# A change to a kernel

A Trainium2 kernel in raw Bass for eight cores. Each change is traced through the code before it is run; then its result is given, and at the end why.

## The reference

~~~python
import jax, jax.numpy as jnp
from jax import lax
import numpy as np
D_MODEL = 1024
BATCH = 8
SEQ = 2048
DEPTH = 1
DEC_BATCH = 16
DEC_SEQ = 64
PAST_LEN = 1024
CHUNK = 64
N_HEADS = 16
HEAD_DIM = 64
ATTN_DIM = N_HEADS * HEAD_DIM
CONV_DIM = 1024
CONV_WIDTH = 3
D_FF = 2816
Q_BLOCK = 128
N_MOD = 9
EPS = 1e-6
OFF_Q = 0
OFF_K = OFF_Q + ATTN_DIM
OFF_V = OFF_K + ATTN_DIM
OFF_F = OFF_V + ATTN_DIM
OFF_B = OFF_F + N_HEADS
OFF_C = OFF_B + CONV_DIM
OFF_X = OFF_C + CONV_DIM
OFF_GA = OFF_X + CONV_DIM
OFF_GC = OFF_GA + ATTN_DIM
IN_COLS = OFF_GC + CONV_DIM
MIX_DIM = ATTN_DIM
kernel_name = "fox_shortconv_macaron_adaln_stream"
def rmsnorm(x, g):
    xf = x.astype(jnp.float32)
    y = xf * lax.rsqrt(jnp.mean(xf * xf, axis=-1, keepdims=True) + EPS)
    return (y * g.astype(jnp.float32)).astype(x.dtype)
def modulate(h, shift, scale):
    return h * (1 + scale[:, None, :]) + shift[:, None, :]
def swiglu(h, w_in, w_out):
    a, b = jnp.split(h @ w_in, 2, axis=-1)
    return (jax.nn.silu(a) * b) @ w_out
def fox_attention(q, k, v, logf, past_k, past_v, past_logf):
    B, H, T, _ = q.shape
    P = past_k.shape[2]
    k_all = jnp.concatenate([past_k.astype(k.dtype), k], axis=2)
    v_all = jnp.concatenate([past_v.astype(v.dtype), v], axis=2)
    F = jnp.cumsum(jnp.concatenate([past_logf.astype(jnp.float32), logf], axis=-1), axis=-1)
    k_pos = jnp.arange(P + T)
    q_pos = P + jnp.arange(T)
    Fq = F[..., P:]
    scale = HEAD_DIM ** -0.5
    def attend(args):
        qb, Fqb, qpb = args
        s = jnp.einsum('bhqd,bhkd->bhqk', qb, k_all, preferred_element_type=jnp.float32) * scale
        s = s + (Fqb[..., :, None] - F[..., None, :])
        s = jnp.where(k_pos[None, :] <= qpb[:, None], s, -jnp.inf)
        p = jax.nn.softmax(s, axis=-1)
        return jnp.einsum('bhqk,bhkd->bhqd', p.astype(v_all.dtype), v_all)
    if T <= Q_BLOCK:
        return attend((q, Fq, q_pos))
    nb = T // Q_BLOCK
    qb = q.reshape(B, H, nb, Q_BLOCK, HEAD_DIM).transpose(2, 0, 1, 3, 4)
    Fqb = Fq.reshape(B, H, nb, Q_BLOCK).transpose(2, 0, 1, 3)
    qpb = q_pos.reshape(nb, Q_BLOCK)
    o = lax.map(attend, (qb, Fqb, qpb))
    return o.transpose(1, 2, 0, 3, 4).reshape(B, H, T, HEAD_DIM)
def short_conv(u, past_u, w):
    T = u.shape[1]
    up = jnp.concatenate([past_u.astype(u.dtype), u], axis=1)
    y = w[0] * up[:, 0:T]
    for j in range(1, CONV_WIDTH):
        y = y + w[j] * up[:, j:j + T]
    return y, up[:, -(CONV_WIDTH - 1):]
def encoder_layer(x, c, past_k, past_v, past_logf, past_u,
                  w_ada, b_ada, g_ffn1, w_ffn1_in, w_ffn1_out, g_mix, w_in, b_f,
                  conv_w, w_out, g_ffn2, w_ffn2_in, w_ffn2_out):
    B, T, _ = x.shape
    mod = jax.nn.silu(c) @ w_ada + b_ada
    sh1, sc1, gt1, sh2, sc2, gt2, sh3, sc3, gt3 = jnp.split(mod, N_MOD, axis=-1)
    h = modulate(rmsnorm(x, g_ffn1), sh1, sc1)
    x = x + 0.5 * gt1[:, None, :] * swiglu(h, w_ffn1_in, w_ffn1_out)
    h = modulate(rmsnorm(x, g_mix), sh2, sc2)
    z = h @ w_in
    def heads(a):
        return a.reshape(B, T, N_HEADS, HEAD_DIM).transpose(0, 2, 1, 3)
    q = heads(z[..., OFF_Q:OFF_K])
    k = heads(z[..., OFF_K:OFF_V])
    v = heads(z[..., OFF_V:OFF_F])
    logf = jax.nn.log_sigmoid((z[..., OFF_F:OFF_B] + b_f).astype(jnp.float32)).transpose(0, 2, 1)
    o_attn = fox_attention(q, k, v, logf, past_k, past_v, past_logf)
    o_attn = o_attn.transpose(0, 2, 1, 3).reshape(B, T, ATTN_DIM)
    u = z[..., OFF_C:OFF_X] * z[..., OFF_X:OFF_GA]
    conv_y, new_u = short_conv(u, past_u, conv_w)
    o_conv = z[..., OFF_B:OFF_C] * conv_y
    m = (jax.nn.sigmoid(z[..., OFF_GA:OFF_GC]) * o_attn
         + jax.nn.sigmoid(z[..., OFF_GC:IN_COLS]) * o_conv)
    x = x + gt2[:, None, :] * (m @ w_out)
    h = modulate(rmsnorm(x, g_ffn2), sh3, sc3)
    x = x + 0.5 * gt3[:, None, :] * swiglu(h, w_ffn2_in, w_ffn2_out)
    return x, k, v, logf, new_u
def setup_inputs(seed: int = 0) -> dict:
    key = jax.random.key(seed)
    ks = jax.random.split(key, 24)
    f32 = jnp.float32
    nrm = lambda k, s, sc: jax.random.normal(k, s, f32) * sc
    gain = lambda k, s: 1.0 + 0.05 * jax.random.normal(k, s, f32)
    return {
        "x_prompt": nrm(ks[0], (BATCH, SEQ, D_MODEL), 1.0),
        "x_sample": nrm(ks[1], (DEC_BATCH, DEC_SEQ, D_MODEL), 1.0),
        "cache_k": nrm(ks[2], (DEPTH, DEC_BATCH, N_HEADS, PAST_LEN, HEAD_DIM), 1.0),
        "cache_v": nrm(ks[3], (DEPTH, DEC_BATCH, N_HEADS, PAST_LEN, HEAD_DIM), 1.0),
        "cache_logf": jax.nn.log_sigmoid(2.5 + jax.random.normal(ks[4], (DEPTH, DEC_BATCH, N_HEADS, PAST_LEN), f32)),
        "state_conv": nrm(ks[5], (DEPTH, DEC_BATCH, CONV_WIDTH - 1, CONV_DIM), 1.0),
        "c_prompt": nrm(ks[6], (BATCH, D_MODEL), 1.0),
        "c_sample": nrm(ks[7], (DEC_BATCH, D_MODEL), 1.0),
        "w_ada": nrm(ks[8], (DEPTH, D_MODEL, N_MOD * D_MODEL), D_MODEL ** -0.5),
        "b_ada": nrm(ks[9], (DEPTH, N_MOD * D_MODEL), 0.02),
        "g_ffn1": gain(ks[10], (DEPTH, D_MODEL)),
        "w_ffn1_in": nrm(ks[11], (DEPTH, D_MODEL, 2 * D_FF), D_MODEL ** -0.5),
        "w_ffn1_out": nrm(ks[12], (DEPTH, D_FF, D_MODEL), D_FF ** -0.5),
        "g_mix": gain(ks[13], (DEPTH, D_MODEL)),
        "w_in": nrm(ks[14], (DEPTH, D_MODEL, IN_COLS), D_MODEL ** -0.5),
        "b_f": jax.random.uniform(ks[15], (DEPTH, N_HEADS), f32, 1.0, 4.0),
        "conv_w": nrm(ks[16], (DEPTH, CONV_WIDTH, CONV_DIM), CONV_WIDTH ** -0.5),
        "w_out": nrm(ks[17], (DEPTH, MIX_DIM, D_MODEL), MIX_DIM ** -0.5),
        "g_ffn2": gain(ks[18], (DEPTH, D_MODEL)),
        "w_ffn2_in": nrm(ks[19], (DEPTH, D_MODEL, 2 * D_FF), D_MODEL ** -0.5),
        "w_ffn2_out": nrm(ks[20], (DEPTH, D_FF, D_MODEL), D_FF ** -0.5),
        "g_final": gain(ks[21], (D_MODEL,)),
    }
def reference(x_prompt, x_sample, cache_k, cache_v, cache_logf, state_conv, c_prompt, c_sample,
              w_ada, b_ada, g_ffn1, w_ffn1_in, w_ffn1_out, g_mix, w_in, b_f, conv_w, w_out,
              g_ffn2, w_ffn2_in, w_ffn2_out, g_final):
    Bp = x_prompt.shape[0]
    empty_kv = jnp.zeros((Bp, N_HEADS, 0, HEAD_DIM), x_prompt.dtype)
    empty_f = jnp.zeros((Bp, N_HEADS, 0), jnp.float32)
    zero_u = jnp.zeros((Bp, CONV_WIDTH - 1, CONV_DIM), x_prompt.dtype)
    xp, xs = x_prompt, x_sample
    kp, vp, fp, up, ksm, vsm, fsm, usm = [], [], [], [], [], [], [], []
    for l in range(DEPTH):
        w = (w_ada[l], b_ada[l], g_ffn1[l], w_ffn1_in[l], w_ffn1_out[l], g_mix[l], w_in[l], b_f[l],
             conv_w[l], w_out[l], g_ffn2[l], w_ffn2_in[l], w_ffn2_out[l])
        xp, k_, v_, f_, u_ = encoder_layer(xp, c_prompt, empty_kv, empty_kv, empty_f, zero_u, *w)
        kp.append(k_); vp.append(v_); fp.append(f_); up.append(u_)
        xs, k_, v_, f_, u_ = encoder_layer(xs, c_sample, cache_k[l], cache_v[l], cache_logf[l],
                                           state_conv[l], *w)
        ksm.append(k_); vsm.append(v_); fsm.append(f_); usm.append(u_)
    y_prompt = rmsnorm(xp, g_final)
    y_sample = rmsnorm(xs, g_final)
    return (y_prompt, y_sample,
            jnp.stack(kp), jnp.stack(vp), jnp.stack(fp), jnp.stack(up),
            jnp.stack(ksm), jnp.stack(vsm), jnp.stack(fsm), jnp.stack(usm))
~~~

## The kernel

This version passes the check below. Parts that the changes do not touch are left out, as marked.

~~~python
import struct
import numpy as np
import concourse.bass as bass
import concourse.mybir as mybir
from concourse.bass_utils import run_bass_kernel_spmd
from contextlib import ExitStack
F32 = mybir.dt.float32
BF16 = mybir.dt.bfloat16
AF = mybir.ActivationFunctionType
ALU = mybir.AluOpType
NCORES = 8
D = 1024
NT = 2176
NPR = 2048
# ... lines 15 to 29 left out
MASKVAL = -30000.0
NSLOT = 8
def bfpair(v):
    hi = struct.unpack("<I", struct.pack("<f", v))[0] >> 16
    return struct.unpack("<f", struct.pack("<I", hi << 16 | hi))[0]
# ... lines 35 to 45 left out
    def mark(self, key):
        self.count += self.step
        self.value[key] = self.count
        return self.h, self.step
# ... lines 50 to 56 left out
    def wait_ge(self, sig, key):
        if self.dry:
            return
        v = sig.at(key)
        if self.met.get(sig.name, 0) < v:
            self.met[sig.name] = v
            self.e.wait_ge(sig.h, v)
# ... lines 64 to 73 left out
        self.add = add
# ... lines 75 to 94 left out
def make_plan():
    plan = []
    def add(k, **kw):
        kw["k"] = k
        plan.append(kw)
# ... lines 100 to 168 left out
        bank = nbank[tb] = stat_bank()
# ... lines 170 to 185 left out
    def pop_mods(m):
        for _ in range(m):
            if modq:
                modq.pop(0)()
# ... lines 190 to 201 left out
    def out_phase(ph, nk, norm=None, p=None, after_x=None, order=ALL):
# ... lines 203 to 208 left out
        for tb in order:
            for mo in range(8):
                bank = cnt["out"] % 4
                cnt["out"] += 1
                add("out", ph=ph, tb=tb, mo=mo, bank=bank, free=list(emptied[bank]))
# ... lines 214 to 254 left out
    def ada_slice(q):
        bank = (4, 5, 6, 4)[q]
        add("ada_slice", q=q, bank=bank, free=list(emptied[bank]))
        emptied[bank] = [("dve", ("ada_slice", q))]
    def first_mm(q):
        for k in (2 * q, 2 * q + 1):
            add("first", i=k)
# ... lines 262 to 277 left out
    many = lambda what, lo, hi: [(what, k) for k in range(lo, hi)]
# ... lines 279 to 303 left out
    def ada_kind(kind):
        bank = stat_bank()
        add("ada", kind=kind, bank=bank, free=list(emptied[bank]))
# ... lines 307 to 322 left out
    rot = {"s": 0, "o": 0, "p": 0, "pt": 0, "stg": 0, "stx": 0, "ob": 0}
# ... lines 324 to 330 left out
    def later(n, fn):
        due.append((gs[0] + n, fn))
    def tick():
        gs[0] += 1
        i = 0
        while i < len(due):
            if due[i][0] <= gs[0]:
                due.pop(i)[1]()
            else:
                i += 1
    def flush():
        while due:
# ... lines 343 to 355 left out
    def proj_units(w, c, g, half, tb, evict, mark=None, last=False):
        box = {}
        cost = 4 * TBS[tb][1] / 512.0
        def u1():
            box["b"] = nxt_of("p", p_banks)
            add("proj", w=w, c=c, g=g, half=half, tb=tb, part=0, bank=box["b"], free=list(emptied[box["b"]]))
        def u2():
            add("proj", w=w, c=c, g=g, half=half, tb=tb, part=1, bank=box["b"], free=[])
            if last:
                ring.done(("in", c, g), ("proj", w, c, tb))
            held.add(box["b"])
            later(1, lambda: (evict(box["b"]), held.discard(box["b"])))
# ... lines 368 to 376 left out
    def v_units(c, tg, last=False):
        tiles = list(range(tg * 4, min(17, tg * 4 + 4)))
        box = {}
        def evict():
            b = box["b"]
# ... lines 382 to 384 left out
        def fin():
            if last:
                ring.done(("in", c, 0), ("vp", c, tg))
            held.add(box["b"])
            later(1, lambda: (evict(), held.discard(box["b"])))
        def u1():
            box["b"] = nxt_of("p", p_banks)
            add("vproj", c=c, tg=tg, tiles=tiles[0:2], bank=box["b"], free=list(emptied[box["b"]]),
                end=len(tiles) <= 2)
            if len(tiles) <= 2:
                fin()
        def u2():
            add("vproj", c=c, tg=tg, tiles=tiles[2:], bank=box["b"], free=[], end=True)
# ... lines 398 to 417 left out
    def conv_units(c):
        units = []
        for tb in range(5):
# ... lines 421 to 430 left out
            def ev_g(b, tb=tb):
                add("cg_out", c=c, tb=tb, bank=b, first=(c, tb) not in attn_done,
# ... lines 433 to 437 left out
            units += proj_units("x", c, 2, 1, tb, ev_x, last=lst)
            units += proj_units("b", c, 3, 1, tb, ev_b)
            units += proj_units("g", c, 3, 0, tb, ev_g, last=lst)
        return units
    def kv_units(c):
        units = []
        for tb in range(5):
            units += k_units(c, tb)
# ... lines 446 to 451 stand in the diff
    def new_step(c):
        n = step_no["n"]
        step_no["n"] += 1
        last_step[c] = n
        return n
    ob_after = {}
    def ob_next():
        x_ = rot["ob"] % 2
        rot["ob"] += 1
        return x_
    def exp_of(n, st, **kw):
        t = st["pt"] = rot["pt"] % 4
        rot["pt"] += 1
        add("exp", n=n, pt=t, bank=st["b"], after=pt_after.get(t), **kw)
        emptied[st["b"]] = [("act", ("exp", n))]
    def prompt_steps(c, qb, hh, obx):
        nt_ = 4 * qb + 4
        steps = []
        box = {}
        for i in range(nt_):
            lo = max(i - 4 * qb, 0) * 128
            st = {}
            def S(i=i, lo=lo, st=st):
                n = st["n"] = new_step(c)
# ... lines 476 to 489 stand in the diff
                        obx["x"] = ob_next()
                    x_ = obx["x"]
                    add("fin", c=c, qb=qb, hh=hh, n=st["n"], bank=box["o"], ob=x_, after=ob_after.get(x_))
                    emptied[box["o"]] = [("dve", ("fin", c, qb, hh))]
                    if hh == 1:
                        later(3, lambda: transpose_out(c, qb, x_, 4))
            steps.append(((512 - lo) / 512.0 + 0.25, S, E, V))
        return steps
    def sample_steps(c, s, obx):
        steps = []
        box = {}
        for part in range(3):
            st = {}
            def S(part=part, st=st):
                n = st["n"] = new_step(c)
                st["b"] = nxt_of("s", S_BANKS)
                add("SS", n=n, c=c, s=s, part=part, bank=st["b"], free=list(emptied[st["b"]]))
                last_sample[c] = n
            def E(part=part, st=st):
                exp_of(st["n"], st, lo=0, hi=512 if part < 2 else 128)
            def V(part=part, st=st):
                if part == 0:
                    box["o"] = nxt_of("o", O_BANKS)
                    box["free"] = list(emptied[box["o"]])
                add("SV", n=st["n"], c=c, s=s, part=part, pt=st["pt"], bank=box["o"],
                    free=box["free"] if part == 0 else [])
                pt_after[st["pt"]] = ("V", st["n"])
                if part == 2:
                    if s == 0:
                        obx["x"] = ob_next()
                    x_ = obx["x"]
                    add("sfin", c=c, s=s, n=st["n"], bank=box["o"], ob=x_, after=ob_after.get(x_))
                    emptied[box["o"]] = [("dve", ("sfin", c, s))]
                    if s == 1:
                        later(5, lambda: transpose_out(c, 4, x_, 1))
            steps.append((1.0 if part < 2 else 0.4, S, E, V))
        return steps
    def transpose_out(c, tb, x_, nt_):
        b = nxt_of("p", p_banks)
        add("tr", c=c, tb=tb, ob=x_, nt=nt_, bank=b, free=list(emptied[b]))
        ob_after[x_] = ("tr", c, tb)
        held.add(b)
        later(1, lambda: (gate_out(c, tb, b), held.discard(b)))
    def gate_out(c, tb, b):
        while ("ga", c, tb) not in marks:
            side_one()
        assert (c, tb) in ga_evicted, (c, tb)
        add("gate_out", c=c, tb=tb, bank=b, first=(c, tb) not in conv_done)
# ... lines 538 to 540 left out
    def side_one():
        cost, fn = side_q.pop(0)
# ... lines 543 to 559 left out
    def f_block(tb):
        bank = nxt_of("p", p_banks)
        add("f", tb=tb, bank=bank, free=list(emptied[bank]))
# ... lines 563 to 610 left out
    for c in range(8):
        xb = {}
        for qb in range(4):
            obx = {}
            for hh in range(2):
                all_steps += [(c,) + s_ for s_ in prompt_steps(c, qb, hh, obx)]
            if qb == 0:
                for s in range(2):
                    all_steps += [(c,) + s_ for s_ in sample_steps(c, s, xb)]
                all_steps.append((c, 0.0, None, None, lambda c=c: (cache_loads(c + 1) if c < 7 else None)))
# ... lines 621 to 642 left out
    for n in range(-LA, N):
        if n >= 0:
            c = all_steps[n][0]
            if c != ncur:
                while side_q:
# ... lines 648 to 657 left out
        if m_ < N:
            c2, w2, S_, E_, V_ = all_steps[m_]
            if m_ > 0 and all_steps[m_ - 1][0] != c2:
                while side_q:
                    tick()
                    side_one()
                tick()
            if S_ is not None:
                S_()
                E_()
        if n < 0:
            continue
        c, w, S_, E_, V_ = all_steps[n]
        done_w += w
# ... lines 672 to 680 stand in the diff
    flush()
    add("conv_state")
    for tb in (2, 3, 4):
        add("x_back", tb=tb, after=last_step[7])
    ring.done("kc", ("V", last_sample[7]))
    out_phase(2, 8, norm=lambda tb, i: n_mod(2, tb, i), p=2, order=MID)
    for q in range(4):
        ring.done(("wout", q), ("out", 2, 3, 7))
# ... lines 689 to 710 left out
def build_program():
# ... lines 712 to 743 left out
    with ExitStack() as ctx:
# ... lines 745 to 748 left out
        RG = sb("RG", [128, 11 * NT], BF16)
# ... lines 750 to 757 left out
        ident_bf = sb("ident_bf", [128, 128], BF16)
        maskneg = sb("maskneg", [128, 128], BF16)
# ... lines 760 to 773 left out
        PB = [ctx.enter_context(nc.psum_tensor("pb%d" % i, [128, 512], F32)) for i in range(8)]
# ... lines 775 to 793 left out
        CH = 16384
        q_aug = [rxb(0, 2 * NT).rearrange("p (h t) -> p h t", h=2),
                 rxb(2 * CH, 2 * NT).rearrange("p (h t) -> p h t", h=2)]
        v_ext = [rxb(8704, 17 * 132).rearrange("p (i h d) -> p i h d", i=17, h=2),
                 rxb(2 * CH + 8704, 17 * 132).rearrange("p (i h d) -> p i h d", i=17, h=2)]
        k_aug = [rxb(CH, 2 * NT).rearrange("p (h t) -> p h t", h=2),
# ... lines 800 to 813 left out
        PT = [RG[:, 8 * NT + i * 512:8 * NT + (i + 1) * 512] for i in range(4)]
# ... lines 815 to 866 left out
        pe_done = sem("pe_done")
        act_done = sem("act_done")
        dve_done = sem("dve_done")
        pool_done = sem("pool_done")
# ... lines 871 to 891 left out
        signals = [pe_done, act_done, dve_done, pool_done, c_in, const_in, wf_in, fcd_out, lf_out, row_first, row_rest,
                   kc_in, vst_in, y_out, cv_out, *slot_in, *ada_in, *x_in, *lfc_in, *x_spilled, *fd_out,
                   *row_in, *kcrow_in, *stg_out.values()]
        def tensor_program(pe):
            mm = pe.e.matmul
            def bank_free(t):
                for who, key in t["free"]:
# ... lines 899 to 903 left out
            for t in plan:
                k = t["k"]
                if k == "stat":
                    p, tb, b = t["p"], t["tb"], t["bank"]
                    n = TBS[tb][1]
                    pe.wait_ge(pool_done, "ones")
                    bank_free(t)
                    if t["summed"]:
                        pe.wait_ge(pool_done, ("add", p, tb, 7))
                        ins = mm(PB[b][:, 0:n], lhsT=ones_bf[:], rhs=SQS[tb % 2][:, 0:n], start=True, stop=True)
                    else:
# ... lines 915 to 919 left out
                        for i in range(8):
                            ins = mm(PB[b][:, 0:n], lhsT=ones_bf[:], rhs=SQB[i][:, 0:n], start=i == 0, stop=i == 7)
                    ins.then_inc(*pe_done.mark(("stat", p, tb)))
                elif k == "ada_slice":
# ... lines 924 to 927 left out
                    for i_, kind in enumerate((1, 0)):
                        v = ada_early(kind, q).rearrange("p (j k n) -> p j k n", j=2, k=8)
                        for j2 in range(2):
                            o = i_ * 6 + j2 * 3
                            for i in range(8):
                                ins = mm(PB[b][:, o:o + 3], lhsT=v[:, j2, i, :], rhs=CSB[:, i * 3:i * 3 + 3],
                                         start=i == 0, stop=i == 7)
                    ins.then_inc(*pe_done.mark(("ada_slice", q)))
                elif k == "ada":
                    kind, b = t["kind"], t["bank"]
                    bank_free(t)
                    for q in range(4):
# ... lines 940 to 942 left out
                        for j2 in range(2):
                            jj = 2 * q + j2
                            for i in range(8):
                                ins = mm(PB[b][:, jj * 3:jj * 3 + 3], lhsT=v[:, j2, i, :],
                                         rhs=CSB[:, i * 3:i * 3 + 3], start=i == 0, stop=i == 7)
                    ins.then_inc(*pe_done.mark(("ada", kind)))
                elif k == "first":
# ... lines 950 to 953 left out
                    for j in range(2):
                        v = wtile(("w1i", j))
                        for a in range(2):
                            ins = mm(PB[2 * a + j][:, 0:512], lhsT=v[:, a, i, :], rhs=H[:, i, 0:512],
                                     start=i == 0, stop=i == 7)
                    ins.then_inc(*pe_done.mark(("first", i)))
                elif k == "ffn":
# ... lines 961 to 965 left out
                    for a, b, free in ((0, n_ % 2, t["free_a"]), (1, 2 + n_ % 2, t["free_b"])):
                        for who, key in free:
                            pe.wait_ge(done[who], key)
                        for i in range(8):
                            ins = mm(PB[b][:, 0:n], lhsT=v[:, a, i, :], rhs=H[:, i, t0:t0 + n],
                                     start=i == 0, stop=i == 7)
                        ins.then_inc(*pe_done.mark(("ffab"[0:2] + "ab"[a], n_)))
                elif k == "out":
# ... lines 974 to 985 left out
                    for q in range(nk):
                        o = (q % 2) * 1024 + mo * 128
                        ins = mm(PB[b][:, 0:n], lhsT=WS[slot_of[tiles[q // 2]]][:, o:o + 128],
                                 rhs=src[:, q, t0:t0 + n], start=q == 0, stop=q == nk - 1)
                    ins.then_inc(*pe_done.mark(("out", ph, tb, mo)))
                elif k == "proj":
# ... lines 992 to 997 left out
                    for i in range(4 * t["part"], 4 * t["part"] + 4):
                        ins = mm(PB[b][:, 0:n], lhsT=v[:, t["half"], i, :], rhs=H[:, i, t0:t0 + n],
# ... lines 1000 to 1002 left out
                elif k == "vproj":
# ... lines 1004 to 1008 left out
                    for ti in t["tiles"]:
                        qi = ti - tg * 4
                        for i in range(8):
                            ins = mm(PB[b][:, qi * 128:(qi + 1) * 128], lhsT=H[:, i, ti * 128:(ti + 1) * 128],
                                     rhs=v[:, 1, i, :], start=i == 0, stop=i == 7)
                    if t["end"]:
                        ins.then_inc(*pe_done.mark(("vp", c, tg)))
                elif k == "f":
# ... lines 1017 to 1021 left out
                    for i in range(8):
                        ins = mm(PB[b][0:16, 0:n], lhsT=wfv[:, i, :], rhs=H[:, i, t0:t0 + n],
                                 start=i == 0, stop=i == 7)
                    ins.then_inc(*pe_done.mark(("f", tb)))
                elif k == "S":
                    c, qb, hh, i, lo, b = t["c"], t["qb"], t["hh"], t["i"], t["lo"], t["bank"]
                    st = c % 2
                    q0 = qb * 512
                    pe.wait_ge(dve_done, ("k", c, i // 4))
                    if c == 0:
                        pe.wait_ge(act_done, ("q", c, qb))
                        pe.wait_ge(row_first, "k")
                        if qb > 0:
                            pe.wait_ge(row_rest, "k")
                    else:
# ... lines 1037 to 1058 stand in the diff
                    qc = NPR + SQ * s
                    if c == 0:
                        pe.wait_ge(act_done, ("q", c, 4))
                        pe.wait_ge(row_rest, "k")
                    else:
                        pe.wait_ge(dve_done, ("q", c, 4))
                        pe.wait_ge(row_in[c % 2], ("k", c))
                    bank_free(t)
                    if part < 2:
                        pe.wait_ge(kc_in, c)
                        pe.wait_ge(kcrow_in[s], c)
                        for i in range(4):
                            for hh in range(2):
                                o = (i * 2 + hh) * 64
                                ins = mm(PB[b][:, o:o + 64],
                                         lhsT=kc_aug[0:68, s, hh, (part * 4 + i) * 128:(part * 4 + i + 1) * 128],
                                         rhs=qa[0:68, hh, qc:qc + SQ], start=True, stop=True)
                    else:
                        pe.wait_ge(dve_done, ("k", c, 4))
                        for hh in range(2):
                            mm(PB[b][:, hh * 64:(hh + 1) * 64], lhsT=ka[0:68, hh, NPR:NPR + 128],
                               rhs=qa[0:68, hh, qc:qc + SQ], start=hh == 0, stop=False, skip_group_check=True)
                        ins = mm(PB[b][:, 0:128], lhsT=ident_bf[:], rhs=mask2[:, s * 128:(s + 1) * 128],
                                 start=False, stop=True, skip_group_check=True)
                    ins.then_inc(*pe_done.mark(("S", t["n"])))
                elif k == "SV":
                    c, s, part, b = t["c"], t["s"], t["part"], t["bank"]
                    bank_free(t)
                    if part < 2:
                        pe.wait_ge(dve_done, ("vc", c))
                        pe.wait_ge(act_done, ("exp", t["n"]))
                        for i in range(4):
                            ins = mm(PB[b][:, 0:132], lhsT=PT[t["pt"]][:, i * 128:(i + 1) * 128],
                                     rhs=vc_ext[:, s, part * 4 + i, :, :].rearrange("p h d -> p (h d)"),
                                     start=part == 0 and i == 0, stop=False)
                    else:
                        pe.wait_ge(dve_done, ("v", c, 4))
                        pe.wait_ge(act_done, ("exp", t["n"]))
                        ins = mm(PB[b][:, 0:132], lhsT=PT[t["pt"]][:, 0:128],
                                 rhs=v_ext[c % 2][:, 16, :, :].rearrange("p h d -> p (h d)"), start=False, stop=True)
                    ins.then_inc(*pe_done.mark(("V", t["n"])))
                elif k == "tr":
# ... lines 1101 to 1104 left out
                    for j in range(t["nt"]):
                        ins = pe.e.transpose(pv[:, j * 128:(j + 1) * 128], OB[t["ob"]][:, j, :], ident_bf[:])
                    ins.then_inc(*pe_done.mark(("tr", c, tb)))
        def scalar_program(act):
            actv = act.e.activation
            for t in plan:
# ... lines 1111 to 1114 left out
                elif k == "sq":
# ... lines 1116 to 1125 left out
                    if t["sqf"] is not None:
                        act.wait_ge(pool_done, t["sqf"])
                    actv(out=SQB[i][:, 0:n], in_=xt(i, tb), func=AF.Square).then_inc(*act_done.mark(("sq", p, tb, i)))
                elif k == "sum":
# ... lines 1130 to 1132 left out
                    if t["after"] is not None:
                        act.wait_ge(pool_done, t["after"])
# ... lines 1135 to 1145 left out
                elif k == "mod":
# ... lines 1147 to 1149 left out
                    for (lo, ln_, seq_) in segs(tb):
                        ins = actv(out=H[:, i, t0 + lo:t0 + lo + ln_], in_=TW[t["t"]][:, lo:lo + ln_], func=AF.Identity,
                                   bias=mod_ap(SH_OF[p], i, seq_), scale=1.0)
                    ins.then_inc(*act_done.mark(("mod", p, tb, i)))
                elif k == "first_out":
                    act.wait_ge(pe_done, ("first", 7))
# ... lines 1156 to 1177 left out
                elif k == "q_out":
# ... lines 1179 to 1184 left out
                    for hh in range(2):
                        ins = actv(out=q_aug[c % 2][0:64, hh, t0:t0 + n], in_=PB[b][hh * 64:(hh + 1) * 64, 0:n],
# ... lines 1187 to 1228 left out
                elif k == "exp":
                    lo, hi = t["lo"], t["hi"]
# ... lines 1231 to 1233 left out
                    actv(out=PT[t["pt"]][:, lo:hi], in_=PB[t["bank"]][:, lo:hi], func=AF.Exp).then_inc(
                        *act_done.mark(("exp", t["n"])))
        def vector_program(dve):
            v = dve.e
            def own(key):
                dve.wait_ge(dve_done, key)
            for t in plan:
# ... lines 1241 to 1264 left out
                elif k == "ada":
# ... lines 1266 to 1268 left out
                    ins = v.tensor_tensor(out=MOD[:, sl24], in0=PB[b][:, 0:24], in1=BADA[:, sl24], op=ALU.add)
                    if kind in ADA_OF:
# ... lines 1271 to 1273 left out
                        ins = v.scalar_tensor_tensor(
# ... lines 1275 to 1283 left out
                elif k == "mod":
                    p, tb, i, b = t["p"], t["tb"], t["i"], t["bank"]
                    x_ = xt(i, tb)
# ... lines 1287 to 1294 left out
                    for (lo, ln_, seq_) in segs(tb):
                        ins = v.scalar_tensor_tensor(
                            out=TW[t["t"]][:, lo:lo + ln_], in0=x_[:, lo:lo + ln_], scalar=der_ap(A_OF[p], i, seq_),
                            in1=PB[b][:, lo:lo + ln_], op0=ALU.mult, op1=ALU.mult)
# ... lines 1299 to 1318 left out
                elif k == "csum":
# ... lines 1320 to 1324 left out
                    if s == 1:
                        dve.wait_ge(pool_done, ("csplit", 0, hf))
# ... lines 1327 to 1332 left out
                elif k == "resid":
                    ph, tb, mo, b = t["ph"], t["tb"], t["mo"], t["bank"]
                    x_ = xt(mo, tb)
# ... lines 1336 to 1345 left out
                    for (lo, ln_, seq_) in segs(tb):
                        ins = v.scalar_tensor_tensor(
# ... lines 1348 to 1351 left out
                elif k == "final":
                    tb, i, b = t["tb"], t["i"], t["bank"]
                    n = TBS[tb][1]
                    x_ = xt(i, tb)
# ... lines 1356 to 1360 left out
                elif k == "k_out":
# ... lines 1362 to 1370 left out
                    for hh in range(2):
                        ins = v.tensor_copy(out=k_aug[c % 2][0:64, hh, t0:t0 + n],
                                            in_=PB[b][hh * 64:(hh + 1) * 64, 0:n])
                    ins.then_inc(*dve_done.mark(("k", c, tb)))
                elif k == "v_out":
# ... lines 1376 to 1379 left out
                    v.tensor_copy(
                        out=v_ext[c % 2][:, tb * 4:tb * 4 + nt_, :, 0:64],
                        in_=PB[b][:, 0:nt_ * 128].rearrange("p (i h d) -> p i h d", i=nt_, h=2)).then_inc(
                        *dve_done.mark(("v", c, tb)))
                elif k == "q_out":
# ... lines 1385 to 1389 left out
                    if c == 1:
                        dve.wait_ge(pool_done, ("f_split", 4))
                    for hh in range(2):
                        ins = v.tensor_scalar(
                            out=q_aug[c % 2][0:64, hh, t0:t0 + n], in0=PB[b][hh * 64:(hh + 1) * 64, 0:n],
                            scalar1=0.125, scalar2=None, op0=ALU.mult)
                    ins.then_inc(*dve_done.mark(("q", c, tb)))
                elif k == "cx_out":
                    c, tb, b = t["c"], t["tb"], t["bank"]
                    t0, n = TBS[tb]
                    if tb == 0:
                        dve.wait_ge(const_in, "conv")
                        if c == 0:
                            dve.wait_ge(pool_done, ("f_split", 4))
                            dve.wait_ge(pool_done, "u_pad")
# ... lines 1405 to 1433 left out
                elif k == "cb_out":
# ... lines 1435 to 1438 left out
                    if tb < 4:
                        ins = v.tensor_tensor(out=T_M[:, 0:n], in0=PB[b][:, 0:n], in1=T_CY[:, 0:n], op=ALU.mult)
                    else:
                        ins = v.tensor_tensor(
# ... lines 1443 to 1446 left out
                elif k == "cg_out":
# ... lines 1448 to 1455 left out
                    if t["first"]:
# ... lines 1457 to 1467 left out
                elif k == "gate_out":
# ... lines 1469 to 1477 left out
                    if t["first"]:
# ... lines 1479 to 1489 left out
                elif k == "fin":
                    c, qb, hh, b = t["c"], t["qb"], t["hh"], t["bank"]
                    ov = PB[b][:, 0:264].rearrange("p (j d) -> p j d", j=4)
                    rr = (qb + hh) % 2
                    rc = REC[:, rr * 4:rr * 4 + 4]
                    dve.wait_ge(pe_done, ("V", t["n"]))
                    v.reciprocal(out=rc, in_=ov[:, :, 64]).then_inc(*dve_done.mark(("rec", c, qb, hh)))
                    if hh == 0:
                        dve.wait_ge(x_spilled[2], 0)
                        dve.wait_ge(pool_done, ("f_split", 4))
                        if t["after"] is not None:
                            dve.wait_ge(pe_done, t["after"])
                    own(("rec", c, qb, hh))
                    v.tensor_tensor(out=OB[t["ob"]][:, :, hh * 64:(hh + 1) * 64], in0=ov[:, :, 0:64],
                                    in1=rc.unsqueeze(2).to_broadcast([128, 4, 64]), op=ALU.mult).then_inc(
                        *dve_done.mark(("fin", c, qb, hh)))
                elif k == "sfin":
                    c, s, b = t["c"], t["s"], t["bank"]
                    rc = REC[:, s * 4:s * 4 + 2]
                    dve.wait_ge(pe_done, ("V", t["n"]))
# ... lines 1510 to 1551 left out
                elif k == "vc_out":
                    c = t["c"]
                    dve.wait_ge(vst_in, c)
                    dve.wait_ge(pool_done, "vc_rows")
                    if t["after"] is not None:
                        dve.wait_ge(pe_done, ("V", t["after"]))
                    v.tensor_copy(out=vc_ext[:, :, :, :, 0:64], in_=VST).then_inc(*dve_done.mark(("vc", c)))
        def gpsimd_program(pool):
            g = pool.e
            last = [None]
            def own():
                if last[0] is not None:
                    pool.wait_ge(pool_done, last[0])
            def end(ins, key):
                ins.then_inc(*pool_done.mark(key))
                last[0] = key
            def split(src, rest, parts, n, key):
                own()
                end(g.tensor_copy(out=parts[:, 0, 0:n], in_=src), (*key, 0))
                own()
                end(g.tensor_tensor(out=rest[:, 0:n], in0=src, in1=parts[:, 0, 0:n], op=ALU.subtract), (*key, 1))
                own()
                end(g.tensor_copy(out=parts[:, 1, 0:n], in_=rest[:, 0:n]), (*key, 2))
                own()
                end(g.tensor_tensor(out=parts[:, 2, 0:n], in0=rest[:, 0:n], in1=parts[:, 1, 0:n],
                                    op=ALU.subtract), key)
            for t in plan:
# ... lines 1579 to 1593 left out
                elif k == "consts":
                    end(g.memset(ones_bf[:], 1.0), "ones")
                    own()
                    end(g.memset(zer_bf[:], 0.0), "zer")
                    own()
                    end(g.affine_select(out=ident_bf[:], in_=zer_bf[:], pattern=[[-1, 128]], compare_op=ALU.not_equal,
                                        fill=1.0, base=0, channel_multiplier=1), "ident")
                    own()
                    end(g.affine_select(out=maskneg[:], in_=zer_bf[:], pattern=[[1, 128]], compare_op=ALU.is_ge,
                                        fill=MASKVAL, base=0, channel_multiplier=-1), "maskneg")
                    for hh in range(2):
# ... lines 1605 to 1607 left out
                        end(g.tensor_copy(out=m0, in_=maskneg[:, 0:64]), ("mask2", 0, hh))
                        own()
                        end(g.affine_select(out=m1, in_=zer_bf[:, 0:64], pattern=[[1, 64]], compare_op=ALU.is_ge,
                                            fill=MASKVAL, base=64, channel_multiplier=-1), ("mask2", 1, hh))
                        own()
                        end(g.affine_select(out=m1, in_=m1, pattern=[[0, 64]], compare_op=ALU.is_ge, fill=MASKVAL,
                                            base=-64, channel_multiplier=1), ("mask2", 2, hh))
                    g.dma_start(out=WF[:], in_=w_f).then_inc(*wf_in.mark(0))
                    pool.wait_ge(x_in[1], 0)
                elif k == "sum":
# ... lines 1618 to 1626 left out
                    end(g.tensor_tensor(out=o[:, 0:n], in0=SQF[0][:, 0:n], in1=SQF[t["s"]][:, 0:n], op=ALU.add),
# ... lines 1628 to 1634 left out
                elif k == "const_rows":
                    st = t["st"]
                    if st == 0:
                        pool.wait_ge(x_spilled[0], 0)
                        pool.wait_ge(x_spilled[1], 0)
                        pool.wait_ge(act_done, ("mod", 1, 1, 7))
                    else:
                        for i in (2, 3):
                            pool.wait_ge(x_spilled[i], 0)
                        for i in range(4):
# ... lines 1645 to 1650 stand in the diff
                    end(g.memset(k_aug[st][64:68, :, :].bitcast(F32), bfpair(-1.0)), ("k_one", st))
                    own()
                    end(g.memset(v_ext[st][:, :, :, 64:66].bitcast(F32), bfpair(2.0)), ("v_one", st))
                elif k == "kc_rows":
                    pool.wait_ge(pe_done, ("out", 1, 3, 7))
                    own()
                    end(g.memset(kc_aug[64:68, :, :, :].bitcast(F32), bfpair(-1.0)), "kc_one")
                    own()
                    end(g.memset(U[:, 0:2], 0.0), "u_pad")
                elif k == "vc_rows":
                    own()
                    pool.wait_ge(act_done, ("sqf", 1, 3, 7))
                    end(g.memset(vc_ext[:, :, :, :, 64:66].bitcast(F32), bfpair(2.0)), "vc_rows")
                elif k == "cache_in":
                    c = t["c"]
                    if t["after"] is not None:
                        pool.wait_ge(pe_done, ("V", t["after"]))
                        pool.wait_ge(dve_done, ("vc", c - 1))
                    own()
# ... lines 1670 to 1675 stand in the diff
                    if tb == 0:
                        pool.wait_ge(x_spilled[2], 0)
                        pool.wait_ge(act_done, ("mod", 1, 2, 7))
                    pool.wait_ge(dve_done, ("ff", tb))
                    split(FFA[:, t0:t0 + n], FR, FHA[:, :, t0:t0 + n], n, ("f_split", tb))
                    own()
                    g.dma_start(out=fd[:, :, t0:t0 + n].rearrange("r h t -> h r t"),
                                in_=FHA[:, :, t0:t0 + n]).then_inc(*fd_out[tb > 0].mark(tb))
                elif k == "row_in" and t["c"] == 0:
                    lo, hi = (0, 512) if t["part"] == 0 else (512, NT)
# ... lines 1686 to 1692 left out
                    g.dma_start(out=q_aug[0][64:65, :, lo:hi], in_=fd[0:1, 0:2, lo:hi]).then_inc(*sig.mark("q"))
                    g.dma_start(out=k_aug[0][65:68, :, lo:hi], in_=fd[:, 0:2, lo:hi]).then_inc(*sig.mark("k"))
        def sync_program(sp):
            s_ = sp.e
            for t in plan:
# ... lines 1698 to 1723 left out
                elif k == "csum":
                    s, hf = t["s"], t["hf"]
                    sp.wait_ge(pool_done, ("csplit", s, hf))
# ... lines 1727 to 1745 left out
                elif k == "cache_in":
                    c = t["c"]
                    sp.wait_ge(fcd_out, (1, 1))
                    sp.wait_ge(pool_done, "kc_one")
                    if t["after"] is not None:
                        sp.wait_ge(pe_done, ("V", t["after"]))
# ... lines 1752 to 1754 left out
                elif k == "row_in" and t["c"] > 0:
# ... lines 1756 to 1759 left out
                    sp.wait_ge(pool_done, ("v_one", 1))
                    if t["after"] is not None:
                        sp.wait_ge(pe_done, ("V", t["after"]))
                    s_.dma_start(out=q_aug[st][64:65, :, :], in_=fd[0:1, 2 * c:2 * c + 2, :]).then_inc(
                        *row_in[st].mark(("q", c)))
                    s_.dma_start(out=k_aug[st][65:68, :, :], in_=fd[:, 2 * c:2 * c + 2, :]).then_inc(
                        *row_in[st].mark(("k", c)))
                elif k == "x_back":
                    tb = t["tb"]
                    sp.wait_ge(x_spilled[tb], 0)
                    sp.wait_ge(pe_done, ("V", t["after"]))
# ... lines 1771 to 1818 left out
def _prep(x_prompt, x_sample, cache_k, cache_v, cache_logf, state_conv, c_prompt, c_sample,
# ... lines 1820 to 1838 left out
    for c in range(8):
        for g in groups:
            t = np.stack([wk[:, :, o + c * 128:o + (c + 1) * 128] for o in g], axis=0)
            parts.append(t.transpose(2, 0, 1, 3).reshape(128, 2048))
# ... lines 1843 to 1853 left out
    for c in range(NCORES):
# ... lines 1855 to 1867 left out
        in_maps.append(m)
    return in_maps
def _assemble(R):
    y_prompt = np.empty((8, NPR, D), np.float32)
    y_sample = np.empty((16, SQ, D), np.float32)
    k_prompt = np.empty((1, 8, 16, NPR, 64), np.float32)
    v_prompt = np.empty((1, 8, 16, NPR, 64), np.float32)
    logf_prompt = np.empty((1, 8, 16, NPR), np.float32)
# ... lines 1876 to 1880 left out
    for c in range(NCORES):
# ... lines 1882 to 1889 left out
        y_prompt[c] = y[:NPR]
        k_prompt[0, c] = kk[:, :NPR]
        v_prompt[0, c] = vv[:, :NPR]
        logf_prompt[0, c] = lf[:, :NPR]
        conv_prompt[0, c] = cv[0]
        for s in range(2):
            sl = slice(NPR + SQ * s, NPR + SQ * (s + 1))
# ... lines 1897 to 1910 left out
~~~

## The check

Each version is built for the chip and then run in the instruction-level simulator with its race detector on. The run must end, and the outputs must be finite and agree with the reference within bounds. A version can fail by a data race, a semaphore race, a deadlock, NaN or inf, wrong values, a read of memory that it has not written, or a refusal by the build. The simulator fills memory that was never written with NaN and refuses most reads of bytes that still belong to an earlier tile.

## Change 1, to the kernel above

~~~diff
--- before.py
+++ after.py
@@ -446,6 +446,7 @@
             units += v_units(c, tb, last=(tb == 4))
         return units
     pt_after = {}
+    held_back = []
     step_no = {"n": 0}
     last_step = {}
     last_sample = {}
@@ -476,14 +477,27 @@
                 st["b"] = nxt_of("s", S_BANKS)
                 add("S", n=n, c=c, qb=qb, hh=hh, i=i, lo=lo, diag=i >= 4 * qb, bank=st["b"],
                     free=list(emptied[st["b"]]))
-            def E(lo=lo, st=st):
+            def E(i=i, lo=lo, st=st):
                 exp_of(st["n"], st, lo=lo, hi=512)
+                if i >= 4 * qb:
+                    add("mask", n=st["n"], pt=st["pt"], lo=lo)
             def V(i=i, lo=lo, st=st):
                 if i == 0:
                     box["o"] = nxt_of("o", O_BANKS)
                     box["free"] = list(emptied[box["o"]])
-                add("V", n=st["n"], c=c, qb=qb, hh=hh, i=i, lo=lo, pt=st["pt"], bank=box["o"],
-                    free=box["free"] if i == 0 else [])
+                jd = lo // 128
+                if i < 4 * qb:
+                    add("V", n=st["n"], c=c, qb=qb, hh=hh, i=i, js=range(4), pt=st["pt"], bank=box["o"],
+                        first=i == 0, masked=False, end=True, free=box["free"] if i == 0 else [])
+                    pt_after[st["pt"]] = ("V", st["n"])
+                    return
+                if jd < 3:
+                    add("V", n=st["n"], c=c, qb=qb, hh=hh, i=i, js=range(jd + 1, 4), pt=st["pt"], bank=box["o"],
+                        first=i == 0, masked=False, end=False, free=box["free"] if i == 0 else [])
+                held_back.append(lambda: V_masked(i, jd, st))
+            def V_masked(i, jd, st):
+                add("V", n=st["n"], c=c, qb=qb, hh=hh, i=i, js=[jd], pt=st["pt"], bank=box["o"],
+                    first=False, masked=True, end=True, free=[])
                 pt_after[st["pt"]] = ("V", st["n"])
                 if i == nt_ - 1:
                     if hh == 0:
@@ -672,9 +686,13 @@
         target = csum[c] * min(1.0, done_w / (wsum[c] * 0.97))
         while side_q and done_c + side_q[0][0] * 0.5 <= target:
             done_c += side_one()
+        while held_back:
+            held_back.pop(0)()
         V_()
         if c < 7 and (n == 6 or (n > 8 and all_steps[n - 6][0] != c and all_steps[n - 5][0] == c)):
             row_loads(c + 1)
+    while held_back:
+        held_back.pop(0)()
     while side_q:
         tick()
         side_one()
@@ -1037,22 +1055,30 @@
                         pe.wait_ge(dve_done, ("q", c, qb))
                         pe.wait_ge(row_in[st], ("k", c))
                     bank_free(t)
-                    ins = mm(PB[b][:, lo:512], lhsT=k_aug[st][0:68, hh, i * 128:(i + 1) * 128],
-                             rhs=q_aug[st][0:68, hh, q0 + lo:q0 + 512], start=True, stop=not t["diag"])
                     if t["diag"]:
-                        ins = mm(PB[b][:, lo:lo + 128], lhsT=ident_bf[:], rhs=maskneg[:], start=False, stop=True)
+                        ins = mm(PB[b][:, lo:lo + 128], lhsT=k_aug[st][0:69, hh, i * 128:(i + 1) * 128],
+                                 rhs=q_aug[st][0:69, hh, q0 + lo:q0 + lo + 128], start=True, stop=True)
+                        lo += 128
+                    if lo < 512:
+                        ins = mm(PB[b][:, lo:512], lhsT=k_aug[st][0:68, hh, i * 128:(i + 1) * 128],
+                                 rhs=q_aug[st][0:68, hh, q0 + lo:q0 + 512], start=True, stop=True,
+                                 skip_group_check=t["diag"])
                     ins.then_inc(*pe_done.mark(("S", t["n"])))
                 elif k == "V":
-                    c, qb, hh, i, lo, b = t["c"], t["qb"], t["hh"], t["i"], t["lo"], t["bank"]
+                    c, qb, hh, i, b = t["c"], t["qb"], t["hh"], t["i"], t["bank"]
                     pe.wait_ge(dve_done, ("v", c, i // 4))
                     bank_free(t)
-                    pe.wait_ge(act_done, ("exp", t["n"]))
+                    if t["masked"]:
+                        pe.wait_ge(pool_done, ("mask", t["n"]))
+                    else:
+                        pe.wait_ge(act_done, ("exp", t["n"]))
                     ov = PB[b][:, 0:264].rearrange("p (j d) -> p j d", j=4)
-                    for j in range(lo // 128, 4):
+                    for j in t["js"]:
                         ins = mm(ov[:, j, 0:65], lhsT=PT[t["pt"]][:, j * 128:(j + 1) * 128],
-                                 rhs=v_ext[c % 2][:, i, hh, 0:65], start=i == 0 and j == 0, stop=i == 4 * qb + j,
-                                 skip_group_check=True)
-                    ins.then_inc(*pe_done.mark(("V", t["n"])))
+                                 rhs=v_ext[c % 2][:, i, hh, 0:65], start=t["first"] and j == t["js"][0],
+                                 stop=i == 4 * qb + j, skip_group_check=True)
+                    if t["end"]:
+                        ins.then_inc(*pe_done.mark(("V", t["n"])))
                 elif k == "SS":
                     c, s, part, b = t["c"], t["s"], t["part"], t["bank"]
                     qa, ka = q_aug[c % 2], k_aug[c % 2]
@@ -1645,6 +1671,14 @@
                             pool.wait_ge(stg_out[("x", i)], (("ks", 0, 2), ("vs", 0, 2), ("ks", 0, 3), ("vs", 0, 3))[i])
                         pool.wait_ge(act_done, ("mod", 1, 3, 7))
                         pool.wait_ge(dve_done, ("flf", 4))
+                    halves = lambda a: a[64:69, :, 0:NPR].rearrange("p h (i x t) -> p h i x t", x=2, t=64)
+                    for x_ in range(2):
+                        own()
+                        end(g.memset(halves(q_aug[st])[:, :, :, x_, :].bitcast(F32),
+                                     bfpair((MASKVAL, 0.0)[x_])), ("q_half", st, x_))
+                        own()
+                        end(g.memset(halves(k_aug[st])[:, :, :, x_, :].bitcast(F32),
+                                     bfpair((0.0, 1.0)[x_])), ("k_half", st, x_))
                     own()
                     end(g.memset(q_aug[st][64:68, :, :].bitcast(F32), bfpair(1.0)), ("q_one", st))
                     own()
@@ -1670,6 +1704,11 @@
                     g.dma_start(out=kc_aug[0:64, :, :, :].rearrange("p s h t -> p (s h t)"),
                                 in_=kcT[c * 64:(c + 1) * 64, :]).then_inc(*kc_in.mark(c))
                     g.dma_start(out=SCR[:, 0:2048], in_=vc[c * 128:(c + 1) * 128, :]).then_inc(*vst_in.mark(c))
+                elif k == "mask":
+                    pt = PT[t["pt"]][:, t["lo"]:t["lo"] + 128]
+                    pool.wait_ge(act_done, ("exp", t["n"]))
+                    end(g.affine_select(out=pt, in_=pt, pattern=[[1, 128]], compare_op=ALU.is_ge, fill=0.0, base=0,
+                                        channel_multiplier=-1), ("mask", t["n"]))
                 elif k == "f_sum":
                     tb = t["tb"]
                     t0, n = TBS[tb]
~~~

### Trace

1. The diff in order.
 - `held_back = []`: a planner list.
 - `E` adds a `mask` entry after each diagonal `exp`.
 - `V` is split: off-diagonal is whole; diagonal gives an unmasked part (`js=range(jd + 1, 4)`, no increment) and a deferred `V_masked` (`js=[jd]`, with `pt_after` and `fin`).
 - The main loop drains `held_back` before `V_()` and once after the loop.
 - PE `S`: the diagonal 128 columns use 69 contraction rows and the rest 68; the `ident_bf`/`maskneg` matmul goes.
 - PE `V`: waits on `("mask", n)` or `("exp", n)`; new start rule; increment only if `end`.
 - Pool `const_rows`: four memsets over rows 64:69.
 - Pool `mask`: in-place `affine_select` on a PT block.

2. Row 68: who writes it? `a[64:69, :, 0:NPR]` splits 2048 columns into i=16, x=2, t=64. A slice is [5, 2, 16, 64] bf16, or 32 fp32 words per run, with an even start. For x=0, q gets -30000 (about -29952 after truncation) and k gets 0; for x=1, q gets 0 and k gets 1. The later memsets over 64:68 restore 1 and -1 there, after `own()`, so only row 68 keeps the halves. The product is nonzero only for k in the second 64 and q in the first 64, which is a future corner. Blocks start at multiples of 128, so the halves line up. The sample columns still use rows 0:68 and never read row 68.

3. Is row 68 ordered before PE reads it? For stage 1, `row_in` waits `("v_one", 1)`, which follows all four half memsets through the `own()` chain, and PE waits `row_in[st]`. For stage 0, PE waits `row_first`, whose DMA is issued on Pool; its own waits are among the left-out lines, but rows 64:68 need the same order. Later heads rewrite rows 0:64, 64 and 65:68 only, so row 68 persists. The waits ahead of the memsets (`x_spilled`, `("mod", 1, ...)`) concern the whole old buffer, not four rows of it.

4. S in PSUM. At lo=0: columns 0:128 with start and stop, then 128:512 with start again. The Trainium skill's page on PSUM says that a first matmul clears the written bits of the bank, not its data, and nothing accumulates in either part, so both survive. At lo=256: 256:384, then 384:512. At lo=384: the new lo is 512, the second matmul is skipped, and `ins` is the first one. `exp` reads lo:512, all freshly written.

5. Can exp overflow without the triangle mask? Unmasked future pairs now lie within one half of 64, so the exponent adds at most 63 values of -logf. With b_f at least 1 and activations of this size, a bad head averages about 0.7 each, or 44; fluctuation and the scaled dot product bring it to roughly 65. The fp32 and bf16 limit is near 88. The corner gives exp of about -30000, which is 0. `affine_select` replaces by selection, so large values leave no product behind.

6. The select keeps q - k >= 0: pattern +1 along q, multiplier -1 along the k partition, fill 0. It is SBUF bf16 in place, as the constant code already does with `m1`. Pool touches no PSUM here. The block is columns lo:lo+128; the unmasked V reads columns from (jd+1)*128, so the two are disjoint.

7. V accumulation. For qb=0, i=0: js is 1..3, start at j=1 clears the bank, and 2 and 3 overwrite on clear bits. The masked j=0 has start False and its bits are clear, so it overwrites. It is planned before the next `V_()`, so i=1 comes later. For qb=2, i=0: start at j=0. For i=8: j 1..3, then masked j=0 with stop. For i=11: only masked j=3, stop and mark. Every step marks `("V", n)` exactly once.

8. Deferred `fin`: does a new group take its output bank first? The drain precedes `V_()`, which allocates the next O bank, so `emptied` already holds `fin`. hh=0 also gets its `obx` before hh=1 needs it. At the end, the drain precedes `flush()` and `x_back`.

9. Does a consumer of V get planned ahead of it and stop the machine? At a head switch the last masked V of head c-1 is drained after the first side units of c. The first target is about 272*1.25/80, near 4 matmuls, so roughly one half-projection precedes it, and an eviction needs a later tick. Masked V depends on exp, Pool and the older `v` copy that it reads, not on that eviction. No cycle appears.

10. Pool order: masks now sit in the plan among `cache_in` entries and weight loads. `cache_in` waits for `("V", t["after"])` and `("vc", c - 1)`; sample V entries are not deferred and precede it. A mask waits for its own exp, already ahead. The order is consistent with the plan wherever it is printed.

11. PT reuse: `after=pt_after.get(t)` is read when exp of step n+LA is planned, with four slots. The former user is step n+LA-4. A masked V of step n-1 is now recorded only in iteration n, after that exp. With LA of 2, the former user is n-2, already drained in iteration n-1, so the wait names the right V. With LA of 3, it would be n-1, the key would be stale, and exp would overwrite a block still to be read. LA is on a left-out line. Four blocks of 512 also just fill the 2048 columns between `8 * NT` and `U`, so the slot count does not reveal LA.

12. With a correct key, exp to the slot follows masked V, which follows mask, which follows the earlier exp; Pool's write is covered by that chain. In-flight masks increment `pool_done` in Pool order; each waiter uses a cumulative count.

13. Weighing: no printed line fails. The riskiest new access is exp rewriting a PT slot against the deferred masked V; the line that should close it is `pt_after[st["pt"]] = ("V", st["n"])` in `V_masked`, provided that the lookahead is at most two. If it is three, a data race would come first. The forecast is a pass, with that residual doubt.

Verdict before the run: it passes the check (chance of passing: 60 in 100).

### Result

The version passed the check. It also gave the right result on a Trainium2 chip.

## Why change 1 passed

A near version produced NaN or inf:

~~~text
NonfiniteError: dt.float32@pb0_set:[[512, 128], [1, 512]]_acted has 6 nonfinite elements, 0.0091552734375%
~~~

From that version to this one:

~~~diff
--- before.py
+++ after.py
@@ -1056,6 +1056,12 @@
                         pe.wait_ge(row_in[st], ("k", c))
                     bank_free(t)
-                    ins = mm(PB[b][:, lo:512], lhsT=k_aug[st][0:68, hh, i * 128:(i + 1) * 128],
-                             rhs=q_aug[st][0:68, hh, q0 + lo:q0 + 512], start=True, stop=True)
+                    if t["diag"]:
+                        ins = mm(PB[b][:, lo:lo + 128], lhsT=k_aug[st][0:69, hh, i * 128:(i + 1) * 128],
+                                 rhs=q_aug[st][0:69, hh, q0 + lo:q0 + lo + 128], start=True, stop=True)
+                        lo += 128
+                    if lo < 512:
+                        ins = mm(PB[b][:, lo:512], lhsT=k_aug[st][0:68, hh, i * 128:(i + 1) * 128],
+                                 rhs=q_aug[st][0:68, hh, q0 + lo:q0 + 512], start=True, stop=True,
+                                 skip_group_check=t["diag"])
                     ins.then_inc(*pe_done.mark(("S", t["n"])))
                 elif k == "V":
@@ -1666,4 +1672,12 @@
                         pool.wait_ge(act_done, ("mod", 1, 3, 7))
                         pool.wait_ge(dve_done, ("flf", 4))
+                    halves = lambda a: a[64:69, :, 0:NPR].rearrange("p h (i x t) -> p h i x t", x=2, t=64)
+                    for x_ in range(2):
+                        own()
+                        end(g.memset(halves(q_aug[st])[:, :, :, x_, :].bitcast(F32),
+                                     bfpair((MASKVAL, 0.0)[x_])), ("q_half", st, x_))
+                        own()
+                        end(g.memset(halves(k_aug[st])[:, :, :, x_, :].bitcast(F32),
+                                     bfpair((0.0, 1.0)[x_])), ("k_half", st, x_))
                     own()
                     end(g.memset(q_aug[st][64:68, :, :].bitcast(F32), bfpair(1.0)), ("q_one", st))
~~~

Moving the causal mask after `exp` means that future pairs are exponentiated first. Without a mask in the scores, a diagonal block has query-key gaps up to 127, and each gap adds that many values of -logf to the score. Row 68 prevents the long gaps: q holds `MASKVAL` (truncated to -29952) in the first 64 columns of each 128, k holds 1.0 in the second 64, and the diagonal matmul contracts `[0:69]`. The pairs left unsuppressed have gaps of at most 63, and `affine_select` zeroes them before the masked `V`, which waits for `("mask", n)`.

The near version lacks both parts, and its diagonal matmul contracts `[0:68]`. Its message names the activated values of `pb0`, 128 by 512, with 6 bad elements: 6 of 65,536 is the printed 0.00915%. Full width fits a step with `lo=0`. The message does not name the pairs, but the two versions differ in effect only by row 68, since the later memsets over `64:68` restore the other rows. Row 68 lowers only the scores of pairs with q in the first 64 and k in the second 64, by 29952. That could not mend a score that was already NaN or inf, so the six were finite scores of such pairs whose `exp` overflowed. In the kernel before the change, the `ident_bf`/`maskneg` matmul lowered the scores of all future pairs before `exp`, so their exponentials stayed finite.

The message shows that a nonfinite activation result stops the run; that the six lay in a block which the select later overwrites follows from the lines that differ. Because the select replaces those values before PE reads them, the chip's outcome for the near version was likely sound, but no chip run of it is shown.

The trace in hindsight. The forecast was right. Steps 2 and 5 decided it: the future corner is suppressed and the remaining gap is at most 63. Step 5's 0.7, 44 and 65 are estimates; the pass supports only that no nonfinite value arose with these inputs. Step 9's "272*1.25/80" rests on left-out cost sums; the printed step weights of one head pair add up to 92.8, but the line that forms `wsum` is left out. Steps 3 and 11 rest on left-out waits and on `LA`. The passing run settles that neither the PT reuse nor row 68 gave a reported race, and that the deferred V caused no deadlock. By step 11's argument the pass speaks against a lookahead of three, but the value of `LA` stays unprinted.

To carry over. When a causal mask moves from the scores to after `exp`, bound the largest unmasked future score, because this checker rejects nonfinite activation results even where a later select overwrites them.
